# A change to a kernel

A Trainium2 kernel in raw Bass. Each change is traced through the code before it is run; then its result is given, and at the end why.

## The inputs

From the reference program:

~~~python
D_MODEL = 2048
BATCH = 1
SEQ = 256
DEPTH = 1
D_MIX = D_MODEL
D_CONF = D_MIX // 2
D_SC = D_MIX - D_CONF
CONF_KERNEL = 31
SC_KERNEL = 3
D_IN_PROJ = 2 * D_CONF + 3 * D_SC
PEER_HEADS = 8
N_KEYS = 128
N_EXPERTS = N_KEYS * N_KEYS
D_KEY = 256
D_HALF = D_KEY // 2
TOPK_HALF = 16
TOPK = 16
TOKEN_BLOCK = 128
LN_EPS = 1e-5
DEEPNORM_ALPHA = (2.0 * DEPTH) ** 0.25
DEEPNORM_BETA = (8.0 * DEPTH) ** -0.25
kernel_name = 'hybrid_conformer_shortconv_peer_layer'
_drawn_inputs = setup_inputs
def setup_inputs(seed: int = 0) -> dict:
    key = jax.random.key(seed)
    ks = jax.random.split(key, 20)
    f32 = jnp.float32
    L = DEPTH
    def nrm(k, shape, scale):
        return jax.random.normal(k, shape, f32) * scale
    return {
        'x': jax.random.normal(ks[0], (BATCH, SEQ, D_MODEL), f32),
        'w_in': nrm(ks[1], (L, D_MODEL, D_IN_PROJ), D_MODEL ** -0.5),
        'b_in': nrm(ks[2], (L, D_IN_PROJ), 0.02),
        'conf_conv_w': nrm(ks[3], (L, CONF_KERNEL, D_CONF), CONF_KERNEL ** -0.5),
        'conf_conv_b': nrm(ks[4], (L, D_CONF), 0.02),
        'conf_ln_g': 1.0 + nrm(ks[5], (L, D_CONF), 0.02),
        'conf_ln_b': nrm(ks[6], (L, D_CONF), 0.02),
        'sc_conv_w': nrm(ks[7], (L, SC_KERNEL, D_SC), SC_KERNEL ** -0.5),
        'sc_conv_b': nrm(ks[8], (L, D_SC), 0.02),
        'w_out': nrm(ks[9], (L, D_MIX, D_MODEL), D_MIX ** -0.5 * DEEPNORM_BETA),
        'b_out': nrm(ks[10], (L, D_MODEL), 0.02),
        'ln1_g': 1.0 + nrm(ks[11], (L, D_MODEL), 0.02),
        'ln1_b': nrm(ks[12], (L, D_MODEL), 0.02),
        'w_q': nrm(ks[13], (L, D_MODEL, PEER_HEADS * D_KEY), D_MODEL ** -0.5),
        'sub_keys': nrm(ks[14], (L, PEER_HEADS, 2, N_KEYS, D_HALF), D_HALF ** -0.5),
        'peer_u': nrm(ks[15], (L, N_EXPERTS, D_MODEL), D_MODEL ** -0.5),
        'peer_v': nrm(ks[16], (L, N_EXPERTS, D_MODEL), DEEPNORM_BETA),
        'ln2_g': 1.0 + nrm(ks[17], (L, D_MODEL), 0.02),
        'ln2_b': nrm(ks[18], (L, D_MODEL), 0.02),
    }
def setup_inputs(seed=0):
    import zlib
    import numpy as np
    out = dict(_drawn_inputs(seed))
    spreads = {}
    factors = {'conf_ln_g': 2.901, 'conf_ln_b': 3.508, 'sc_conv_b': 2.734, 'ln2_g': 2.826, 'ln2_b': 2.842}
    for name, (base, spread) in spreads.items():
        noise = np.random.default_rng([zlib.crc32(name.encode()), seed]).standard_normal(out[name].shape)
        drawn = base * np.exp(spread * noise) if base else spread * noise
        out[name] = __import__('jax').numpy.asarray(drawn.astype(out[name].dtype))
    for name, factor in factors.items():
        out[name] = (out[name] * factor).astype(out[name].dtype)
    return out
~~~

## The kernel

This version passes the check below. Parts that the changes do not touch are left out, as marked.

~~~python
import concourse.bass as bass
from concourse import mybir
from contextlib import ExitStack
P = 128
T = 256
TB = T // P
D = 2048
KT = D // P
HALF = KT // 2
CONF_TILES = 8
SC_TILES = 8
TAPS = 31
SC_TAPS = 3
HEADS = 8
TOPK = 16
N_KEYS = 128
DCH = 512
NCH = D // DCH
GROUP = 4
GROUPS = N_KEYS // GROUP
QUARTER = 32
GROUPS_Q = QUARTER // GROUP
BATCH = 8
PARTS = 3
ALPHA = 2.0 ** 0.25
EPS = 1e-5
RAW = 4
SPLIT = 4
LEAD = 3
HLEAD = LEAD + 1
AHEAD = 6
UP_FIRST = 12
UP_LOOPS = 6
UP_BATCHES = 3
U_CONF = 0
U_SC = U_CONF + 2 * 2 * CONF_TILES
U_OUT = U_SC + 3 * 2 * SC_TILES
U_Q = U_OUT + NCH * HALF
U_PRE = U_Q + 2 * 2 * HEADS
U_MAIN = U_PRE + AHEAD * GROUP * 2
STEP = 4
GSTEP = GROUP * STEP
U_TAIL = U_MAIN + (GROUPS - AHEAD) * GSTEP
U_END = U_TAIL + AHEAD * 2 * GROUP
PC_B = 0
PC_CW = PC_B + 2 * CONF_TILES + 3 * SC_TILES
PC_CB = PC_CW + CONF_TILES * TAPS
PC_LG = PC_CB + CONF_TILES
PC_LB = PC_LG + CONF_TILES
PC_SW = PC_LB + CONF_TILES
PC_SB = PC_SW + SC_TILES * SC_TAPS
PC_END = PC_SB + SC_TILES
def build(nc, x_t, x_nat, w_in, w_out, w_q, u_w, v_w, params, sub_keys, b_out, ln1_g, ln1_b, ln2_g, ln2_b, out):
# ... lines 54 to 57 left out
    ALU = mybir.AluOpType
    ACT = mybir.ActivationFunctionType
    AX = mybir.AxisListType
    ds = bass.ds
    ctx = ExitStack()
    with ctx:
        def sb(name, shape, dt, where=ctx):
            return where.enter_context(nc.sbuf_tensor(name, shape, dt))
        def sem(name):
            return ctx.enter_context(nc.semaphore(name))
# ... lines 68 to 73 left out
        iota = sb("iota", [P, P], f32)
# ... lines 75 to 108 left out
        route = ExitStack()
# ... lines 110 to 114 left out
        hidx = [sb(f"hidx{i}", [P, TB, TOPK], u32, route) for i in range(2)]
        cv = sb("cv", [P, TB, TOPK], f32, route)
        cidx = sb("cidx", [P, TB, TOPK], u32, route)
        hidx_f = sb("hidx_f", [P, TB, 2 * HEADS, TOPK], f32, route)
        tv = sb("tv", [P, TB, HEADS, TOPK], f32, route)
        tci = sb("tci", [P, TB, HEADS, TOPK], u32, route)
        tab_u = sb("tab_u", [P, 2, TB, HEADS, TOPK], u32, route)
        tab_f = sb("tab_f", [P, 2, TB, HEADS, TOPK], f32, route)
        eq = [sb(f"eq{i}", [P, HEADS, TOPK, TOPK], f32, route) for i in range(2)]
        sel = sb("sel", [P, 3, TB, HEADS, TOPK], f32, route)
        ssum = sb("ssum", [P, TB, HEADS], f32, route)
        route.close()
# ... lines 127 to 129 left out
        bank = [ctx.enter_context(nc.psum_tensor(f"bank{i}", [P, DCH], f32)) for i in range(8)]
# ... lines 131 to 144 left out
        iota_done = sem("iota_done")
# ... lines 146 to 171 left out
        x1lo_done = sem("x1lo_done")
# ... lines 173 to 175 left out
        rt = sem("rt")
# ... lines 177 to 195 left out
        out_done = sem("out_done")
        block = ctx.enter_context(nc.Block())
        PER_HEAD = 2 * 11 + 2 + 12
        def place(m):
            q = m // (T // BATCH) if isinstance(m, int) else 0
            return QUARTER * q, BATCH * m - T * q
        def wait_lo(engine, u, slot_u):
            engine.wait_ge(lo_odd if slot_u % 2 else lo_even, u + (1 if slot_u % 2 else 2))
        @block.sync
        def _(sp):
            def load(slot, src, u=None):
                if u is not None:
                    wait_lo(sp, u - RAW, slot)
                sp.dma_start(raw[:, slot, :], src).then_inc(raw_in[slot], 16)
            def load_x(c):
                sp.dma_start(xt_raw[:, 4 * c:4 * c + 4, :], x_t[:, 4 * c:4 * c + 4, :]).then_inc(xt_in[c], 16)
# ... lines 212 to 219 left out
            def stream(src, base, first, end):
                with sp.Fori(first // RAW, end // RAW) as i:
                    for s in range(RAW):
                        load(s, src[RAW * i + s], base + RAW * i + s)
            stream(w_in, 0, RAW, 4 * RAW)
            sp.dma_start(acc[:, :, :], x_nat.rearrange("(b p) d -> p b d", p=P)).then_inc(xn_in, 16)
            stream(w_in, 0, 4 * RAW, 7 * RAW)
            sp.dma_start(bo[:, :], b_out.to_broadcast([P, D])).then_inc(bo_in, 16)
            stream(w_in, 0, 7 * RAW, 10 * RAW)
            sp.dma_start(keys[:, :], sub_keys).then_inc(keys_in, 16)
            stream(w_in, 0, 10 * RAW, U_OUT)
            stream(w_out, U_OUT, 0, U_Q - U_OUT)
            for dst, src in ((ln_g, ln1_g), (ln_b, ln1_b)):
                sp.dma_start(dst, src.to_broadcast([P, D])).then_inc(ln1_in, 16)
            stream(w_q, U_Q, 0, U_PRE - U_Q)
            stream(u_w, U_PRE, 0, U_MAIN - U_PRE)
# ... lines 236 to 243 left out
            for dst, src in ((ln2g, ln2_g), (ln2b, ln2_b)):
                sp.dma_start(dst, src.to_broadcast([P, D])).then_inc(ln2_in, 16)
            for d in range(NCH):
                for b in range(TB):
# ... lines 248 to 252 left out
        def _(pool):
            nc.gpsimd.iota(iota[:, :], [[1, P]], base=0, channel_multiplier=0,
                           allow_small_or_imprecise_dtypes=True).then_inc(iota_done, 1)
            pool.wait_ge(iota_done, 1)
            nc.gpsimd.tensor_copy(iota_t[:, :, :], iota[:, :].unsqueeze(2).to_broadcast([P, P, BATCH]))\
                .then_inc(iota_done, 1)
            nc.gpsimd.memset(ident[:, :], 0.0).then_inc(pool_done, 1)
            nc.gpsimd.memset(ones[:, :], 1.0 / (CONF_TILES * P)).then_inc(pool_done, 1)
# ... lines 261 to 271 left out
        def _(act):
            act.dma_start(prm[:, :], params).then_inc(prm_in, 16)
            def hi(u, slot_u):
                act.wait_ge(raw_in[slot_u % RAW], 16 // RAW * (u - slot_u % RAW) + 16)
                if not isinstance(u, int) or u >= SPLIT:
                    act.wait_ge(used, USED0 + u - (SPLIT - 1))
                nc.scalar.activation(w_hi[slot_u % SPLIT][:, :], raw[:, slot_u % RAW, :], ACT.Copy).then_inc(hi_done, 1)
            def x_hi(c):
                act.wait_ge(xt_in[c], 16)
                nc.scalar.activation(xt_hi[:, 4 * c:4 * c + 4, :], xt_raw[:, 4 * c:4 * c + 4, :],
                                     ACT.Copy).then_inc(xhi_done, 1)
# ... lines 283 to 319 left out
            def stream_hi(first, n):
                for u in range(first, first + n):
                    hi(u, u)
# ... lines 323 to 347 left out
            with act.Fori(0, HEADS // 2) as i:
                for b in range(4):
# ... lines 350 to 355 left out
                    hi(u + HLEAD + 1, U_Q + 2 * b + HLEAD + 1)
            def gelu(c, bank_no, u_next, again=True):
                act.wait_ge(used, USED0 + u_next)
                if again:
                    act.wait_ge(clo_done, c - AHEAD * GROUP + 1)
                nc.scalar.activation(stash[:, ds(c % (AHEAD * GROUP), 1), :].rearrange("p a t -> p (a t)"),
                                     bank[bank_no][:, 0:T], ACT.Gelu).then_inc(gelu_done, 1)
            def gates_out(m, slot, t0, b):
                act.wait_ge(g_done, m + 1)
                nc.scalar.activation(gates[:, ds(slot, QUARTER), ds(t0, BATCH)].rearrange("p e t -> p t e"),
                                     bank[2 + b][:, :].rearrange("p (t w e) -> p t w e", w=2, e=QUARTER)[:, :, 0, :],
                                     ACT.Copy).then_inc(gates_up, 1)
            def coef_hi(c, r, j):
                act.wait_ge(cf_done, c + 1)
                nc.scalar.activation(c_hi[r][:, j, :],
                                     stash[:, ds(c % (AHEAD * GROUP), 1), :].rearrange("p a t -> p (a t)"),
                                     ACT.Copy).then_inc(chi_done, 1)
            for c in range(UP_FIRST):
                stream_hi(U_PRE + 2 * c + HLEAD, 2)
                if c == 3:
                    act.wait_ge(rt_exp_in, 1)
                    nc.scalar.activation(sel[:, 2], sel[:, 2], ACT.Exp).then_inc(rt_exp, 1)
                gelu(c, c % 2, U_PRE + 2 * c + 2, False)
            act.wait_ge(sel_tr, 1)
            nc.scalar.activation(gate_t[:, 0, :], bank[5][:, 0:T], ACT.Copy).then_inc(tabs_copied, 1)
            def up_pair(i):
                u = U_PRE + 2 * UP_FIRST + 4 * i
                ur = U_PRE + 2 * UP_FIRST
                for b in range(2):
                    m = 2 * UP_BATCHES * i + UP_BATCHES * b
                    for s in range(2):
                        hi(u + 2 * b + HLEAD + s, ur + 2 * b + HLEAD + s)
                    for r in range(UP_BATCHES):
                        gates_out(m + r, *place(m + r), (b * UP_BATCHES + r) % 2)
                    gelu(UP_FIRST + 2 * i + b, b, u + 2 * b + 2, False)
            with act.Fori(0, UP_LOOPS - 1) as i:
                up_pair(i)
            up_pair(UP_LOOPS - 1)
            for c in range(GROUP):
                coef_hi(c, 0, c)
            def group(g, par, ups, builds):
                for j in range(GROUP):
                    if ups:
                        u, ur = U_MAIN + GSTEP * g + STEP * j, U_MAIN + STEP * j
                    else:
                        u, ur = U_TAIL + 2 * GROUP * (g - GROUPS + AHEAD) + 2 * j, U_TAIL + 2 * j
                    if not (isinstance(g, int) and g == GROUPS - 1):
                        coef_hi(GROUP * (g + 1) + j, (par + 1) % 2, j)
                    n = STEP if ups else 2
                    for s in range(n):
                        if s == n - 1 and builds:
                            m = GROUP * (g + 1) + j + T // BATCH
                            gates_out(m, QUARTER * (((g + 1) // GROUPS_Q + 1) % 2),
                                      BATCH * (GROUP * ((g + 1) % GROUPS_Q) + j), j % 2)
                        if not (isinstance(u, int) and u + HLEAD + s >= U_END):
                            hi(u + HLEAD + s, ur + HLEAD + s)
                    if ups:
                        gelu(GROUP * (g + AHEAD) + j, j % 2, u + STEP)
# ... lines 414 to 428 left out
        def _(dve):
            tt = nc.vector.tensor_tensor
            ts = nc.vector.tensor_scalar
            stt = nc.vector.scalar_tensor_tensor
            def lo(u, slot_u):
                if slot_u % 2 == 0:
                    dve.wait_ge(hi_done, u + 1)
                    tt(w_lo[slot_u % SPLIT][:, :], raw[:, slot_u % RAW, :], w_hi[slot_u % SPLIT][:, :].bitcast(f32),
                       ALU.subtract).then_inc(lo_even, 2)
            def stream_lo(first, n):
                for u in range(first, first + n):
                    lo(u, u)
# ... lines 441 to 443 left out
            def x_lo(c):
                dve.wait_ge(xhi_done, c + 1)
                tt(xt_lo[:, 4 * c:4 * c + 4, :], xt_raw[:, 4 * c:4 * c + 4, :],
                   xt_hi[:, 4 * c:4 * c + 4, :].bitcast(f32), ALU.subtract).then_inc(xlo_done, 1)
# ... lines 448 to 453 left out
            def tap(t, k, first_wait):
                a = apad[:, ds(t, 1), k:k + T]
                w = prm[:, ds(PC_CW + TAPS * t + k, 1)]
                s = cacc[:, k % 2, ds(t, 1), :]
                dve.wait_ge(taps_done, TAPS0 + first_wait)
                if k == 0:
                    i = ts(s, a, w, prm[:, ds(PC_CB + t, 1)], ALU.mult, ALU.add)
                elif k == 1:
                    i = ts(s, a, w, None, ALU.mult)
                else:
                    i = stt(s, a, w, s, ALU.mult, ALU.add)
                i.then_inc(taps_done, 1)
            def layer_norm(count, g, b_, done):
                n = [count]
                def link(ins):
                    n[0] += 1
                    ins.then_inc(ln_chain, 1)
# ... lines 471 to 478 left out
                def centre(d, b):
                    sl = slice(d * DCH, (d + 1) * DCH)
                    link(stt(acc[:, b, sl], acc[:, b, sl], mv[:, b, 0:1], g[:, sl], ALU.subtract, ALU.mult))
                    return n[0]
# ... lines 483 to 487 left out
                for k, (d, b) in enumerate(chunks):
# ... lines 489 to 491 left out
                    dve.wait_ge(ln_chain, max(ready[k], r))
                    stt(acc[:, b, sl], acc[:, b, sl], rstd[:, b, :], b_[:, sl], ALU.mult, ALU.add).then_inc(done, 1)
                    if done is x1_done and k >= 2:
                        x1_lo(k - 2)
# ... lines 496 to 498 left out
            def x1_lo(n):
                k4, b = 4 * (n // TB), n % TB
                dve.wait_ge(x1hi_done, n + 1)
                tt(xt_lo[:, k4:k4 + 4, b * P:(b + 1) * P], bank[n][:, :].rearrange("p (k t) -> p k t", t=P),
                   xt_hi[:, k4:k4 + 4, b * P:(b + 1) * P].bitcast(f32), ALU.subtract).then_inc(x1lo_done, 1)
            H1 = 14
            stream_lo(U_CONF + LEAD, 4)
            with dve.Fori(0, CONF_TILES // 2) as i:
                for b in range(2):
# ... lines 508 to 510 left out
                    stt(apad[:, ds(t, 1), TAPS - 1:TAPS - 1 + T].rearrange("p a t -> p (a t)"), bank[b][:, 0:T],
                        prm[:, ds(PC_B + 2 * t, 1)], sig[:, b, :], ALU.add, ALU.mult).then_inc(glu_done, 1)
                    dve.wait_ge(glu_done, GLU0 + t + 1)
                    for s in range(4):
# ... lines 515 to 519 left out
            for b in range(TB):
                stt(acc[:, b, :], acc[:, b, :], ALPHA, bo[:, :], ALU.mult, ALU.add).then_inc(xres_done, 1)
                stream_lo(U_SC + LEAD + 4 + b, 1)
            T1 = H1 * CONF_TILES
            H2 = TAPS - H1
            LO_AT = (1, 4, 7, 10, 13, H2 - 1)
            MIX_AT = 9
# ... lines 527 to 559 left out
            dve.wait_ge(taps_done, TAPS0 + T1 + H2 * CONF_TILES)
            tt(cacc[:, 0, :, :], cacc[:, 0, :, :], cacc[:, 1, :, :], ALU.add).then_inc(cconv_done, 1)
            stream_lo(o + 6, 3)
            dve.wait_ge(mean_done, 1)
# ... lines 564 to 572 left out
            tt(cacc[:, 0, :, :], cacc[:, 0, :, :], lnt[:, 0, :].unsqueeze(1).to_broadcast([P, CONF_TILES, T]),
               ALU.mult).then_inc(cnorm_done, 1)
            stream_lo(o + 13, 1)
            for h in range(2):
# ... lines 577 to 581 left out
            for d in range(NCH):
# ... lines 583 to 586 left out
                for b in range(TB):
                    sl = acc[:, b, d * DCH:(d + 1) * DCH]
                    tt(sl, y_banks[d][b][:, :], sl, ALU.add).then_inc(ln_chain, 1)
                for b in range(TB):
                    dve.wait_ge(ln_chain, 2 * TB * d + b + 1)
# ... lines 592 to 596 left out
            NEG = -3.0e38
            def top16(src, rest, v, idx, first):
                steps = [
                    lambda b: nc.vector.max(v(b, 0), src(b)),
                    lambda b: nc.vector.max_index(idx(b, 0), v(b, 0), src(b)),
                    lambda b: nc.vector.match_replace(rest(b), v(b, 0), src(b), NEG),
                    lambda b: nc.vector.max(v(b, 1), rest(b)),
                    lambda b: nc.vector.max_index(idx(b, 1), v(b, 1), rest(b)),
                ]
                needs = [None, 0, 0, 2, 3]
                for n, step in enumerate(steps):
                    for b in range(TB):
                        if needs[n] is not None:
                            dve.wait_ge(rt, first + 2 * needs[n] + b + 1)
                            dve.nop(nofuse=True)
                        step(b).then_inc(rt, 1)
            dve.wait_ge(iota_done, 2)
            dve.wait_ge(x1lo_done, 8)
            nc.vector.memset(ssum[:, :, :], 0.0).then_inc(rt, PER_HEAD)
            with dve.Fori(0, HEADS // 2) as i:
                for b4 in range(4):
                    u = U_Q + 8 * i + 2 * b4 + LEAD
                    t = 4 * i + b4
                    h = 2 * i + b4 // 2
                    r0 = PER_HEAD * (h + 1) + 11 * (b4 % 2)
                    for s in range(2):
                        lo(u + s, U_Q + 2 * b4 + LEAD + s)
                    dve.wait_ge(s_ready, SC0 + t + 1)
                    dve.nop(nofuse=True)
                    top16(lambda b: bank[2 + b4 % 2][:, b * P:(b + 1) * P],
                          lambda b: srest[:, b, :],
                          lambda b, e: hv[b4 % 2][:, b, 8 * e:8 * e + 8],
                          lambda b, e: hidx[b4 % 2][:, b, 8 * e:8 * e + 8], r0)
                    dve.wait_ge(rt, r0 + 10)
                    nc.vector.tensor_copy(hidx_f[:, :, ds(t, 1), :].rearrange("p b a k -> p b (a k)"),
                                          hidx[b4 % 2][:, :, :]).then_inc(rt, 1)
                    if b4 % 2:
                        r1 = PER_HEAD * (h + 1) + 22
                        dve.wait_ge(rt, r1)
                        for b in range(TB):
                            tt(cand[:, b, :, :],
                               hv[0][:, b, :].unsqueeze(2).to_broadcast([P, TOPK, TOPK]),
                               hv[1][:, b, :].unsqueeze(1).to_broadcast([P, TOPK, TOPK]), ALU.add).then_inc(rt, 1)
                        dve.wait_ge(rt, r1 + 2)
                        dve.nop(nofuse=True)
                        top16(lambda b: cand[:, b, :, :].rearrange("p a k -> p (a k)"),
                              lambda b: crest[:, b, :],
                              lambda b, e: cv[:, b, 8 * e:8 * e + 8],
                              lambda b, e: cidx[:, b, 8 * e:8 * e + 8], r1 + 2)
                        dve.wait_ge(rt, r1 + 12)
                        nc.vector.tensor_copy(tv[:, :, ds(h, 1), :].rearrange("p b a k -> p b (a k)"),
                                              cv[:, :, :]).then_inc(rt, 1)
                        nc.vector.tensor_copy(tci[:, :, ds(h, 1), :].rearrange("p b a k -> p b (a k)"),
                                              cidx[:, :, :]).then_inc(rt, 1)
            R = [PER_HEAD * (HEADS + 1)]
            def link(ins):
                R[0] += 1
                ins.then_inc(rt, 1)
            stream_lo(U_PRE + LEAD, 1)
            dve.wait_ge(rt, R[0])
            tt(sel[:, 2], tv[:, :, :, :], tv[:, :, :, 0:1].to_broadcast([P, TB, HEADS, TOPK]),
               ALU.subtract).then_inc(rt_exp_in, 1)
            link(nc.vector.tensor_single_scalar(tab_u[:, 0], tci[:, :, :, :], 4, ALU.logical_shift_right))
            link(nc.vector.tensor_single_scalar(tab_u[:, 1], tci[:, :, :, :], 15, ALU.bitwise_and))
            dve.wait_ge(rt, R[0])
            link(nc.vector.tensor_copy(tab_f[:, :, :, :, :], tab_u[:, :, :, :, :]))
            stream_lo(U_PRE + LEAD + 1, 1)
            dve.wait_ge(rt, R[0])
            n_eq = 0
            lo_next = U_PRE + LEAD + 2
            for half in range(2):
                for b in range(TB):
                    e = eq[n_eq % 2]
                    n_eq += 1
                    mine = hidx_f[:, b, :, :].rearrange("p (h two) k -> p h two k", two=2)[:, :, half, :]
                    link(tt(e[:, :, :, :], tab_f[:, half, b].unsqueeze(3).to_broadcast([P, HEADS, TOPK, TOPK]),
                            iota[:, 0:TOPK].unsqueeze(1).unsqueeze(1).to_broadcast([P, HEADS, TOPK, TOPK]),
                            ALU.is_equal))
                    stream_lo(lo_next, 1)
                    dve.wait_ge(rt, R[0])
                    link(tt(e[:, :, :, :], e[:, :, :, :], mine.unsqueeze(2).to_broadcast([P, HEADS, TOPK, TOPK]),
                            ALU.mult))
                    stream_lo(lo_next + 1, 1)
                    dve.wait_ge(rt, R[0])
                    link(nc.vector.tensor_reduce(sel[:, half, b], e[:, :, :, :], AX.X, ALU.add))
                    lo_next += 2
            dve.wait_ge(rt_exp, 1)
            link(nc.vector.tensor_reduce(ssum[:, :, :], sel[:, 2], AX.X, ALU.add))
            stream_lo(lo_next, 1)
            dve.wait_ge(rt, R[0])
            link(nc.vector.reciprocal(ssum[:, :, :], ssum[:, :, :]))
            stream_lo(lo_next + 1, 1)
            dve.wait_ge(rt, R[0])
            tt(sel[:, 2], sel[:, 2], ssum[:, :, :].unsqueeze(3).to_broadcast([P, TB, HEADS, TOPK]),
               ALU.mult).then_inc(sel_done, 1)
            lo_next += 2
            stream_lo(lo_next, U_PRE + 2 * UP_FIRST + LEAD - lo_next)
            dve.wait_ge(sel_tr, 1)
            nc.vector.tensor_copy(tab1[:, :], bank[4][:, 0:T]).then_inc(tabs_done, 1)
            nc.vector.tensor_copy(tab2[:, :], bank[4][:, T:2 * T]).then_inc(tabs_done, 1)
            dve.wait_ge(tabs_copied, 1)
            tt(gate_r[:, :], bank[5][:, 0:T], gate_t[:, 0, :], ALU.subtract).then_inc(tabs_done, 1)
            dve.wait_ge(tabs_done, 3)
            nc.vector.tensor_copy(gate_t[:, 1, :], gate_r[:, :]).then_inc(tabs_done, 1)
            dve.wait_ge(tabs_done, 4)
            tt(gate_t[:, 2, :], gate_r[:, :], gate_t[:, 1, :], ALU.subtract).then_inc(tabs_done, 1)
            dve.wait_ge(tabs_done, 5)
            def onehot2(m, key0, t0):
                if not (isinstance(m, int) and m == 0):
                    dve.wait_ge(oh_chain, m)
                tt(oh2[:, :, :], iota_t[:, ds(key0, QUARTER), :],
                   tab2[:, ds(t0, BATCH)].unsqueeze(1).to_broadcast([P, QUARTER, BATCH]), ALU.is_equal)\
                    .then_inc(oh_first, 1)
            def onehot1(m, t0, b):
                if not (isinstance(m, int) and m < 2):
                    dve.wait_ge(g_done, m - 1)
                tt(oh1[b][:, :, :], iota_t[:, :, :],
                   tab1[:, ds(t0, BATCH)].unsqueeze(1).to_broadcast([P, P, BATCH]), ALU.is_equal).then_inc(oh_done, 1)
            def gated(m, t0, b):
                dve.wait_ge(oh_first, m + 1)
                tt(oh2g[b][:, :, :, :], oh2[:, :, :].unsqueeze(1).to_broadcast([P, PARTS, QUARTER, BATCH]),
                   gate_t[:, :, ds(t0, BATCH)].unsqueeze(2).to_broadcast([P, PARTS, QUARTER, BATCH]),
                   ALU.mult).then_inc(oh_chain, 1)
            def build(m, key0, t0, b):
                onehot2(m, key0, t0)
                onehot1(m, t0, b)
                gated(m, t0, b)
            def gates_add(m, slot, t0, b):
                dve.wait_ge(gates_up, m + 1)
                sl = gates[:, ds(slot, QUARTER), ds(t0, BATCH)].rearrange("p e t -> p t e")
                tt(sl, bank[2 + b][:, :].rearrange("p (t w e) -> p t w e", w=2, e=QUARTER)[:, :, 1, :], sl,
                   ALU.add).then_inc(gates_done, 1)
            build(0, 0, 0, 0)
            build(1, 0, BATCH, 1)
            last = (GROUPS_Q + 1) * GROUP
            def up_pair(i):
                u = U_PRE + 2 * UP_FIRST + 4 * i + LEAD
                ur = U_PRE + 2 * UP_FIRST + LEAD
                for r in range(2 * UP_BATCHES):
                    m = 2 * UP_BATCHES * i + r
                    if r % UP_BATCHES < 2:
                        s = 2 * (r // UP_BATCHES) + r % UP_BATCHES
                        lo(u + s, ur + s)
                    gates_add(m, *place(m), r % 2)
                    if not isinstance(m, int) or m + 2 < last:
                        slot, t0 = place(m + 2)
                        build(m + 2, slot, t0, r % 2)
            with dve.Fori(0, UP_LOOPS - 1) as i:
                up_pair(i)
            up_pair(UP_LOOPS - 1)
            def stashed(c):
                return stash[:, ds(c % (AHEAD * GROUP), 1), :].rearrange("p a t -> p (a t)")
            def coef(c, slot, gates_needed):
                dve.wait_ge(gelu_done, c + 1)
                dve.wait_ge(gates_done, GATES0 + gates_needed)
                tt(stashed(c), stashed(c), gates[:, ds(slot, 1), :].rearrange("p a t -> p (a t)"),
                   ALU.mult).then_inc(cf_done, 1)
            def coef_lo(c, r, j):
                dve.wait_ge(chi_done, c + 1)
                tt(c_lo[r][:, j, :], stashed(c), c_hi[r][:, j, :].bitcast(f32), ALU.subtract).then_inc(clo_done, 1)
            dve.wait_ge(xres_done, 3)
            for c in range(GROUP):
                coef(c, c, T // BATCH)
            for c in range(GROUP):
                coef_lo(c, 0, c)
            def add_v(u_next, c, b2):
                dve.wait_ge(used, USED0 + u_next)
                for b in range(TB):
                    sl = acc[:, b, c * DCH:(c + 1) * DCH]
                    i = tt(sl, bank[4 + 2 * (b2 % 2) + b][:, :], sl, ALU.add)
                i.then_inc(acc_done, 1)
            def group(g, par, ups, builds):
                more = not (isinstance(g, int) and g == GROUPS - 1)
                for j in range(GROUP):
                    if ups:
                        u, ur = U_MAIN + GSTEP * g + STEP * j, U_MAIN + STEP * j
                    else:
                        u, ur = U_TAIL + 2 * GROUP * (g - GROUPS + AHEAD) + 2 * j, U_TAIL + 2 * j
                    m = GROUP * (g + 1) + j + T // BATCH
                    t0 = BATCH * (GROUP * ((g + 1) % GROUPS_Q) + j)
                    slot = QUARTER * (((g + 1) // GROUPS_Q + 1) % 2)
                    c = GROUP * (g + 1) + j
                    def split(s):
                        if not (isinstance(u, int) and u + LEAD + s >= U_END):
                            lo(u + LEAD + s, ur + LEAD + s)
                    if more:
                        coef(c, GROUP * ((g + 1) % (2 * GROUPS_Q)) + j, (T // BATCH) * ((g + 1) // GROUPS_Q + 1))
                    if builds:
                        onehot2(m, QUARTER * ((g + 1) // GROUPS_Q + 1), t0)
                    split(0)
                    if more:
                        coef_lo(c, (par + 1) % 2, j)
                    if builds:
                        onehot1(m, t0, j % 2)
                    split(1)
                    if builds:
                        gated(m, t0, j % 2)
                    if ups:
                        split(2)
                    add_v(u + 2, j, j)
                    if ups:
                        split(3)
                    if builds:
                        gates_add(m, slot, t0, j % 2)
# ... lines 801 to 818 left out
        def _(pe):
            mm = nc.tensor.matmul
            def stationary_unit(u, slot_u, half, dst):
                wait_lo(pe, u, slot_u)
                hi_w, lo_w = w_hi[slot_u % SPLIT], w_lo[slot_u % SPLIT]
                for k in range(HALF):
                    kk = HALF * half + k
                    sl = slice(k * P, (k + 1) * P)
                    st, en = half == 0 and k == 0, half == 1 and k == HALF - 1
                    mm(dst, hi_w[:, sl], xt_hi[:, kk, :], start=st, stop=False)
                    mm(dst, hi_w[:, sl], xt_lo[:, kk, :], start=False, stop=False)
                    i = mm(dst, lo_w[:, sl], xt_hi[:, kk, :], start=False, stop=en)
                i.then_inc(used, 1)
# ... lines 832 to 840 left out
            with pe.Fori(0, SC_TILES // 4) as i:
                for b in range(4):
# ... lines 843 to 846 left out
                    for w in range(3):
                        for h in range(2):
                            n = 6 * b + 2 * w + h
                            stationary_unit(U_SC + 24 * i + n, U_SC + n, h, bank[2 * w + b % 2][:, 0:T])
            def out_units(u0, k0, d, first, last):
                for n in range(4):
                    wait_lo(pe, u0 + n, u0 + n)
# ... lines 854 to 891 left out
            pe.wait_ge(keys_in, 16)
            def scores(t, b4, h_pair):
                pe.wait_ge(qt_done, t + 1)
                pe.wait_ge(rt, PER_HEAD * (2 * h_pair + b4 // 2) + 11 * (b4 % 2) + 6)
                for b in range(TB):
                    i = mm(bank[2 + b4 % 2][:, b * P:(b + 1) * P], q_t[b4 % 2][:, b * P:(b + 1) * P],
                           keys[:, ds(N_KEYS * t, N_KEYS)], start=True, stop=True)
                i.then_inc(s_ready, 1)
            with pe.Fori(0, HEADS // 2) as i:
                for b4 in range(4):
                    t = 4 * i + b4
                    n = 2 * b4
                    if b4 == 0:
                        pe.wait_ge(x1lo_done, 4)
                    stationary_unit(U_Q + 8 * i + n, U_Q + n, 0, bank[b4 % 2][:, 0:T])
                    if b4 == 0:
                        pe.wait_ge(x1lo_done, 8)
                    if b4:
                        scores(t - 1, b4 - 1, i)
                    stationary_unit(U_Q + 8 * i + n + 1, U_Q + n + 1, 1, bank[b4 % 2][:, 0:T])
                scores(4 * i + 3, 3, i)
            def up(c, c_ring, u, ur, between=None):
                if not (isinstance(c, int) and c < 2):
                    pe.wait_ge(gelu_done, c - 1)
                for h in range(2):
                    stationary_unit(u + h, ur + h, h, bank[c_ring % 2][:, 0:T])
                    if h == 0 and between:
                        between()
# ... lines 920 to 927 left out
            i.then_inc(sel_tr, 1)
            def gate_batch(m, b):
                pe.wait_ge(oh_done, m + 1)
                pe.wait_ge(oh_chain, m + 1)
                if not (isinstance(m, int) and m < 2):
                    pe.wait_ge(gates_done, GATES0 + m - 1)
                for t in range(BATCH):
                    mm(bank[2 + b][:, 2 * t * QUARTER:2 * (t + 1) * QUARTER], oh1[b][:, :, t],
                       oh2g[b][:, 0:2, :, t].rearrange("p w e -> p (w e)"), start=True, stop=False)
                    i = mm(bank[2 + b][:, 2 * t * QUARTER:(2 * t + 1) * QUARTER], oh1[b][:, :, t],
                           oh2g[b][:, 2, :, t], start=False, stop=True)
                i.then_inc(g_done, 1)
            def up_pair(i):
                for b in range(2):
                    m = 2 * UP_BATCHES * i + UP_BATCHES * b
                    up(UP_FIRST + 2 * i + b, b, U_PRE + 2 * UP_FIRST + 4 * i + 2 * b, U_PRE + 2 * UP_FIRST + 2 * b,
                       lambda: gate_batch(m, b * UP_BATCHES % 2))
                    for r in range(1, UP_BATCHES):
                        gate_batch(m + r, (b * UP_BATCHES + r) % 2)
            with pe.Fori(0, UP_LOOPS - 1) as i:
                up_pair(i)
            up_pair(UP_LOOPS - 1)
            def down(n, par, j, u, ur, free):
                if free:
                    pe.wait_ge(acc_done, n - 1)
                for h in range(2):
                    wait_lo(pe, u + h, ur + h)
                    hi_w, lo_w = w_hi[(ur + h) % SPLIT], w_lo[(ur + h) % SPLIT]
                    for e in range(2):
                        w1, w2 = hi_w[:, e * DCH:(e + 1) * DCH], lo_w[:, e * DCH:(e + 1) * DCH]
                        for b in range(TB):
                            dst = bank[4 + 2 * (j % 2) + b][:, :]
                            a1 = c_hi[par][:, 2 * h + e, b * P:(b + 1) * P]
                            a2 = c_lo[par][:, 2 * h + e, b * P:(b + 1) * P]
                            mm(dst, a1, w1, start=h == 0 and e == 0, stop=False)
                            mm(dst, a1, w2, start=False, stop=False)
                            i = mm(dst, a2, w1, start=False, stop=h == 1 and e == 1)
                    i.then_inc(used, 1)
            def group(g, par, ups, builds):
                first = isinstance(g, int) and g == 0
                for j in range(GROUP):
                    if ups:
                        u, ur = U_MAIN + GSTEP * g + STEP * j, U_MAIN + STEP * j
                    else:
                        u, ur = U_TAIL + 2 * GROUP * (g - GROUPS + AHEAD) + 2 * j, U_TAIL + 2 * j
                    if j == 0:
                        pe.wait_ge(clo_done, GROUP * (g + 1))
                    down(GROUP * g + j, par % 2, j, u, ur, not (first and j < 2))
                    if ups:
                        up(GROUP * (g + AHEAD) + j, j, u + 2, ur + 2,
                           (lambda: gate_batch(GROUP * (g + 1) + j + T // BATCH, j % 2)) if builds else None)
            group(0, 0, True, True)
            with pe.Fori(0, 11) as p:
                for b in range(2):
# ... lines 982 to 989 left out
_OUT_SHAPE = (1, T, D)
def kernel(**inputs):
# ... lines 992 to 998 left out
    def stationary_units(w):
        n = w.shape[1] // P
        return w.reshape(2, HALF, P, n, P).transpose(3, 0, 2, 1, 4)
# ... lines 1002 to 1027 left out
    for name, value in laid.items():
        value = _np.ascontiguousarray(value)
        arrays[f"in_{name}_dram"] = value
        args.append(nc.dram_tensor(f"in_{name}_dram", value.shape, _mybir.dt.from_np(value.dtype),
                                   kind="ExternalInput").ap())
    args.append(nc.dram_tensor("out_dram", _OUT_SHAPE[1:], _mybir.dt.float32, kind="ExternalOutput").ap())
# ... lines 1034 to 1037 left out
~~~

## The check

Each version is built for the chip and then run in the instruction-level simulator with its race detector on. The run must end, and the outputs must be finite and agree with the reference within bounds. A version can fail by a data race, a semaphore race, a deadlock, NaN or inf, wrong values, a read of memory that it has not written, or a refusal by the build. The simulator fills memory that was never written with NaN and refuses most reads of bytes that still belong to an earlier tile.

## Change 1, to the kernel above

~~~diff
--- before.py
+++ after.py
@@ -29,9 +29,8 @@
 LEAD = 3
 HLEAD = LEAD + 1
 AHEAD = 6
-UP_FIRST = 12
-UP_LOOPS = 6
-UP_BATCHES = 3
+UP_FIRST = 8
+UP_LOOPS = 8
 U_CONF = 0
 U_SC = U_CONF + 2 * 2 * CONF_TILES
 U_OUT = U_SC + 3 * 2 * SC_TILES
@@ -115,12 +114,13 @@
         hidx = [sb(f"hidx{i}", [P, TB, TOPK], u32, route) for i in range(2)]
         cv = sb("cv", [P, TB, TOPK], f32, route)
         cidx = sb("cidx", [P, TB, TOPK], u32, route)
-        hidx_f = sb("hidx_f", [P, TB, 2 * HEADS, TOPK], f32, route)
+        hidx_f = sb("hidx_f", [P, TB, 2 * HEADS, TOPK], bf16, route)
         tv = sb("tv", [P, TB, HEADS, TOPK], f32, route)
         tci = sb("tci", [P, TB, HEADS, TOPK], u32, route)
         tab_u = sb("tab_u", [P, 2, TB, HEADS, TOPK], u32, route)
-        tab_f = sb("tab_f", [P, 2, TB, HEADS, TOPK], f32, route)
-        eq = [sb(f"eq{i}", [P, HEADS, TOPK, TOPK], f32, route) for i in range(2)]
+        tab_f = sb("tab_f", [P, 2, TB, HEADS, TOPK], bf16, route)
+        iota16 = sb("iota16", [P, TOPK, TOPK], bf16, route)
+        eq = [sb(f"eq{i}", [P, HEADS, TOPK, TOPK], bf16, route) for i in range(2)]
         sel = sb("sel", [P, 3, TB, HEADS, TOPK], f32, route)
         ssum = sb("ssum", [P, TB, HEADS], f32, route)
         route.close()
@@ -196,9 +196,15 @@
         out_done = sem("out_done")
         block = ctx.enter_context(nc.Block())
         PER_HEAD = 2 * 11 + 2 + 12
-        def place(m):
-            q = m // (T // BATCH) if isinstance(m, int) else 0
-            return QUARTER * q, BATCH * m - T * q
+        def batches(g, j):
+            if isinstance(g, int) and g == 0:
+                for r in range(2):
+                    n = 2 * j + r
+                    yield n + T // BATCH, QUARTER, QUARTER, BATCH * n, n % 2
+            else:
+                q = (g + 1) // GROUPS_Q + 1
+                n = GROUP * ((g + 1) % GROUPS_Q) + j
+                yield GROUP * (g + 1) + j + T // BATCH, QUARTER * q, QUARTER * (q % 2), BATCH * n, j % 2
         def wait_lo(engine, u, slot_u):
             engine.wait_ge(lo_odd if slot_u % 2 else lo_even, u + (1 if slot_u % 2 else 2))
         @block.sync
@@ -378,19 +384,15 @@
                 gelu(c, c % 2, U_PRE + 2 * c + 2, False)
             act.wait_ge(sel_tr, 1)
             nc.scalar.activation(gate_t[:, 0, :], bank[5][:, 0:T], ACT.Copy).then_inc(tabs_copied, 1)
-            def up_pair(i):
-                u = U_PRE + 2 * UP_FIRST + 4 * i
-                ur = U_PRE + 2 * UP_FIRST
-                for b in range(2):
-                    m = 2 * UP_BATCHES * i + UP_BATCHES * b
-                    for s in range(2):
-                        hi(u + 2 * b + HLEAD + s, ur + 2 * b + HLEAD + s)
-                    for r in range(UP_BATCHES):
-                        gates_out(m + r, *place(m + r), (b * UP_BATCHES + r) % 2)
-                    gelu(UP_FIRST + 2 * i + b, b, u + 2 * b + 2, False)
-            with act.Fori(0, UP_LOOPS - 1) as i:
-                up_pair(i)
-            up_pair(UP_LOOPS - 1)
+            with act.Fori(0, UP_LOOPS) as i:
+                u = U_PRE + 2 * UP_FIRST + 4 * i + HLEAD
+                ur = U_PRE + 2 * UP_FIRST + HLEAD
+                for n in range(4):
+                    m = 4 * i + n
+                    hi(u + n, ur + n)
+                    if n % 2:
+                        gelu(UP_FIRST + 2 * i + n // 2, n // 2, u - HLEAD + n + 1, False)
+                    gates_out(m, 0, BATCH * m, n % 2)
             for c in range(GROUP):
                 coef_hi(c, 0, c)
             def group(g, par, ups, builds):
@@ -404,9 +406,8 @@
                     n = STEP if ups else 2
                     for s in range(n):
                         if s == n - 1 and builds:
-                            m = GROUP * (g + 1) + j + T // BATCH
-                            gates_out(m, QUARTER * (((g + 1) // GROUPS_Q + 1) % 2),
-                                      BATCH * (GROUP * ((g + 1) % GROUPS_Q) + j), j % 2)
+                            for m, _, slot, t0, r in batches(g, j):
+                                gates_out(m, slot, t0, r)
                         if not (isinstance(u, int) and u + HLEAD + s >= U_END):
                             hi(u + HLEAD + s, ur + HLEAD + s)
                     if ups:
@@ -612,21 +613,22 @@
                         step(b).then_inc(rt, 1)
             dve.wait_ge(iota_done, 2)
             dve.wait_ge(x1lo_done, 8)
+            stream_lo(U_Q + LEAD, 6 - LEAD)
+            nc.vector.tensor_copy(iota16[:, :, :], iota[:, 0:TOPK].unsqueeze(2).to_broadcast([P, TOPK, TOPK]))\
+                .then_inc(iota_done, 1)
             nc.vector.memset(ssum[:, :, :], 0.0).then_inc(rt, PER_HEAD)
             with dve.Fori(0, HEADS // 2) as i:
                 for b4 in range(4):
-                    u = U_Q + 8 * i + 2 * b4 + LEAD
                     t = 4 * i + b4
                     h = 2 * i + b4 // 2
                     r0 = PER_HEAD * (h + 1) + 11 * (b4 % 2)
-                    for s in range(2):
-                        lo(u + s, U_Q + 2 * b4 + LEAD + s)
                     dve.wait_ge(s_ready, SC0 + t + 1)
                     dve.nop(nofuse=True)
                     top16(lambda b: bank[2 + b4 % 2][:, b * P:(b + 1) * P],
                           lambda b: srest[:, b, :],
                           lambda b, e: hv[b4 % 2][:, b, 8 * e:8 * e + 8],
                           lambda b, e: hidx[b4 % 2][:, b, 8 * e:8 * e + 8], r0)
+                    lo(U_Q + 8 * i + 2 * b4 + 6, U_Q + 2 * b4 + 6)
                     dve.wait_ge(rt, r0 + 10)
                     nc.vector.tensor_copy(hidx_f[:, :, ds(t, 1), :].rearrange("p b a k -> p b (a k)"),
                                           hidx[b4 % 2][:, :, :]).then_inc(rt, 1)
@@ -652,7 +654,10 @@
             def link(ins):
                 R[0] += 1
                 ins.then_inc(rt, 1)
-            stream_lo(U_PRE + LEAD, 1)
+            lo_next = [U_PRE + 6]
+            def lo_even_unit():
+                lo(lo_next[0], lo_next[0])
+                lo_next[0] += 2
             dve.wait_ge(rt, R[0])
             tt(sel[:, 2], tv[:, :, :, :], tv[:, :, :, 0:1].to_broadcast([P, TB, HEADS, TOPK]),
                ALU.subtract).then_inc(rt_exp_in, 1)
@@ -660,37 +665,43 @@
             link(nc.vector.tensor_single_scalar(tab_u[:, 1], tci[:, :, :, :], 15, ALU.bitwise_and))
             dve.wait_ge(rt, R[0])
             link(nc.vector.tensor_copy(tab_f[:, :, :, :, :], tab_u[:, :, :, :, :]))
-            stream_lo(U_PRE + LEAD + 1, 1)
+            lo_even_unit()
             dve.wait_ge(rt, R[0])
-            n_eq = 0
-            lo_next = U_PRE + LEAD + 2
-            for half in range(2):
-                for b in range(TB):
-                    e = eq[n_eq % 2]
-                    n_eq += 1
-                    mine = hidx_f[:, b, :, :].rearrange("p (h two) k -> p h two k", two=2)[:, :, half, :]
-                    link(tt(e[:, :, :, :], tab_f[:, half, b].unsqueeze(3).to_broadcast([P, HEADS, TOPK, TOPK]),
-                            iota[:, 0:TOPK].unsqueeze(1).unsqueeze(1).to_broadcast([P, HEADS, TOPK, TOPK]),
-                            ALU.is_equal))
-                    stream_lo(lo_next, 1)
-                    dve.wait_ge(rt, R[0])
-                    link(tt(e[:, :, :, :], e[:, :, :, :], mine.unsqueeze(2).to_broadcast([P, HEADS, TOPK, TOPK]),
-                            ALU.mult))
-                    stream_lo(lo_next + 1, 1)
-                    dve.wait_ge(rt, R[0])
-                    link(nc.vector.tensor_reduce(sel[:, half, b], e[:, :, :, :], AX.X, ALU.add))
-                    lo_next += 2
+            dve.wait_ge(iota_done, 3)
+            decodes = [(half, b) for half in range(2) for b in range(TB)]
+            def matches(n):
+                half, b = decodes[n]
+                link(tt(eq[n % 2][:, :, :, :], tab_f[:, half, b].unsqueeze(2).to_broadcast([P, HEADS, TOPK, TOPK]),
+                        iota16[:, :, :].unsqueeze(1).to_broadcast([P, HEADS, TOPK, TOPK]), ALU.is_equal))
+            matches(0)
+            for n, (half, b) in enumerate(decodes):
+                e = eq[n % 2]
+                mine = hidx_f[:, b, :, :].rearrange("p (h two) k -> p h two k", two=2)[:, :, half, :]
+                if n % 2:
+                    lo_even_unit()
+                dve.wait_ge(rt, R[0])
+                link(tt(e[:, :, :, :], e[:, :, :, :], mine.unsqueeze(3).to_broadcast([P, HEADS, TOPK, TOPK]),
+                        ALU.mult))
+                if n % 2 == 0:
+                    lo_even_unit()
+                product = R[0]
+                if n + 1 < len(decodes):
+                    matches(n + 1)
+                dve.wait_ge(rt, product)
+                link(nc.vector.tensor_reduce(sel[:, half, b], e[:, :, :, :].rearrange("p h j k -> p h k j"),
+                                             AX.X, ALU.add))
+                if n == 2:
+                    lo_even_unit()
             dve.wait_ge(rt_exp, 1)
             link(nc.vector.tensor_reduce(ssum[:, :, :], sel[:, 2], AX.X, ALU.add))
-            stream_lo(lo_next, 1)
             dve.wait_ge(rt, R[0])
             link(nc.vector.reciprocal(ssum[:, :, :], ssum[:, :, :]))
-            stream_lo(lo_next + 1, 1)
+            lo_even_unit()
             dve.wait_ge(rt, R[0])
             tt(sel[:, 2], sel[:, 2], ssum[:, :, :].unsqueeze(3).to_broadcast([P, TB, HEADS, TOPK]),
                ALU.mult).then_inc(sel_done, 1)
-            lo_next += 2
-            stream_lo(lo_next, U_PRE + 2 * UP_FIRST + LEAD - lo_next)
+            while lo_next[0] < U_PRE + 2 * UP_FIRST + LEAD:
+                lo_even_unit()
             dve.wait_ge(sel_tr, 1)
             nc.vector.tensor_copy(tab1[:, :], bank[4][:, 0:T]).then_inc(tabs_done, 1)
             nc.vector.tensor_copy(tab2[:, :], bank[4][:, T:2 * T]).then_inc(tabs_done, 1)
@@ -728,22 +739,18 @@
                    ALU.add).then_inc(gates_done, 1)
             build(0, 0, 0, 0)
             build(1, 0, BATCH, 1)
-            last = (GROUPS_Q + 1) * GROUP
-            def up_pair(i):
+            with dve.Fori(0, UP_LOOPS) as i:
                 u = U_PRE + 2 * UP_FIRST + 4 * i + LEAD
                 ur = U_PRE + 2 * UP_FIRST + LEAD
-                for r in range(2 * UP_BATCHES):
-                    m = 2 * UP_BATCHES * i + r
-                    if r % UP_BATCHES < 2:
-                        s = 2 * (r // UP_BATCHES) + r % UP_BATCHES
-                        lo(u + s, ur + s)
-                    gates_add(m, *place(m), r % 2)
-                    if not isinstance(m, int) or m + 2 < last:
-                        slot, t0 = place(m + 2)
-                        build(m + 2, slot, t0, r % 2)
-            with dve.Fori(0, UP_LOOPS - 1) as i:
-                up_pair(i)
-            up_pair(UP_LOOPS - 1)
+                for n in range(4):
+                    m = 4 * i + n
+                    lo(u + n, ur + n)
+                    gates_add(m, 0, BATCH * m, n % 2)
+                    if n < 2:
+                        build(m + 2, 0, BATCH * (m + 2), n % 2)
+                    else:
+                        nxt = m + 2
+                        build(nxt, QUARTER * (nxt // (T // BATCH)), BATCH * (nxt % (T // BATCH)), n % 2)
             def stashed(c):
                 return stash[:, ds(c % (AHEAD * GROUP), 1), :].rearrange("p a t -> p (a t)")
             def coef(c, slot, gates_needed):
@@ -772,17 +779,29 @@
                         u, ur = U_MAIN + GSTEP * g + STEP * j, U_MAIN + STEP * j
                     else:
                         u, ur = U_TAIL + 2 * GROUP * (g - GROUPS + AHEAD) + 2 * j, U_TAIL + 2 * j
-                    m = GROUP * (g + 1) + j + T // BATCH
-                    t0 = BATCH * (GROUP * ((g + 1) % GROUPS_Q) + j)
-                    slot = QUARTER * (((g + 1) // GROUPS_Q + 1) % 2)
                     c = GROUP * (g + 1) + j
+                    turn = list(batches(g, j)) if builds else []
+                    if isinstance(g, int) and g == 0:
+                        coef(c, GROUP + j, T // BATCH)
+                        lo(u + LEAD, ur + LEAD)
+                        coef_lo(c, 1, j)
+                        for s in range(1, 3):
+                            lo(u + LEAD + s, ur + LEAD + s)
+                        add_v(u + 2, j, j)
+                        for m, key0, slot, t0, r in turn:
+                            gates_add(m, slot, t0, r)
+                            if m + 2 < 2 * GROUP + T // BATCH:
+                                build(m + 2, key0, t0 + 2 * BATCH, r)
+                        lo(u + LEAD + 3, ur + LEAD + 3)
+                        continue
+                    m, key0, slot, t0, r = turn[0] if builds else (None,) * 5
                     def split(s):
                         if not (isinstance(u, int) and u + LEAD + s >= U_END):
                             lo(u + LEAD + s, ur + LEAD + s)
                     if more:
                         coef(c, GROUP * ((g + 1) % (2 * GROUPS_Q)) + j, (T // BATCH) * ((g + 1) // GROUPS_Q + 1))
                     if builds:
-                        onehot2(m, QUARTER * ((g + 1) // GROUPS_Q + 1), t0)
+                        onehot2(m, key0, t0)
                     split(0)
                     if more:
                         coef_lo(c, (par + 1) % 2, j)
@@ -897,19 +916,19 @@
                     i = mm(bank[2 + b4 % 2][:, b * P:(b + 1) * P], q_t[b4 % 2][:, b * P:(b + 1) * P],
                            keys[:, ds(N_KEYS * t, N_KEYS)], start=True, stop=True)
                 i.then_inc(s_ready, 1)
-            with pe.Fori(0, HEADS // 2) as i:
+            def q_tiles(i, last):
                 for b4 in range(4):
-                    t = 4 * i + b4
                     n = 2 * b4
-                    if b4 == 0:
-                        pe.wait_ge(x1lo_done, 4)
-                    stationary_unit(U_Q + 8 * i + n, U_Q + n, 0, bank[b4 % 2][:, 0:T])
-                    if b4 == 0:
-                        pe.wait_ge(x1lo_done, 8)
-                    if b4:
-                        scores(t - 1, b4 - 1, i)
                     stationary_unit(U_Q + 8 * i + n + 1, U_Q + n + 1, 1, bank[b4 % 2][:, 0:T])
-                scores(4 * i + 3, 3, i)
+                    if not (last and b4 == 3):
+                        stationary_unit(U_Q + 8 * i + n + 2, U_Q + n + 2, 0, bank[(b4 + 1) % 2][:, 0:T])
+                    scores(4 * i + b4, b4, i)
+            pe.wait_ge(x1lo_done, 4)
+            stationary_unit(U_Q, U_Q, 0, bank[0][:, 0:T])
+            pe.wait_ge(x1lo_done, 8)
+            with pe.Fori(0, HEADS // 2 - 1) as i:
+                q_tiles(i, False)
+            q_tiles(HEADS // 2 - 1, True)
             def up(c, c_ring, u, ur, between=None):
                 if not (isinstance(c, int) and c < 2):
                     pe.wait_ge(gelu_done, c - 1)
@@ -937,16 +956,11 @@
                     i = mm(bank[2 + b][:, 2 * t * QUARTER:(2 * t + 1) * QUARTER], oh1[b][:, :, t],
                            oh2g[b][:, 2, :, t], start=False, stop=True)
                 i.then_inc(g_done, 1)
-            def up_pair(i):
+            with pe.Fori(0, UP_LOOPS) as i:
                 for b in range(2):
-                    m = 2 * UP_BATCHES * i + UP_BATCHES * b
                     up(UP_FIRST + 2 * i + b, b, U_PRE + 2 * UP_FIRST + 4 * i + 2 * b, U_PRE + 2 * UP_FIRST + 2 * b,
-                       lambda: gate_batch(m, b * UP_BATCHES % 2))
-                    for r in range(1, UP_BATCHES):
-                        gate_batch(m + r, (b * UP_BATCHES + r) % 2)
-            with pe.Fori(0, UP_LOOPS - 1) as i:
-                up_pair(i)
-            up_pair(UP_LOOPS - 1)
+                       lambda: gate_batch(4 * i + 2 * b, 0))
+                    gate_batch(4 * i + 2 * b + 1, 1)
             def down(n, par, j, u, ur, free):
                 if free:
                     pe.wait_ge(acc_done, n - 1)
@@ -973,9 +987,12 @@
                     if j == 0:
                         pe.wait_ge(clo_done, GROUP * (g + 1))
                     down(GROUP * g + j, par % 2, j, u, ur, not (first and j < 2))
+                    turn = list(batches(g, j)) if builds else []
+                    if len(turn) == 2:
+                        gate_batch(turn[0][0], turn[0][4])
                     if ups:
                         up(GROUP * (g + AHEAD) + j, j, u + 2, ur + 2,
-                           (lambda: gate_batch(GROUP * (g + 1) + j + T // BATCH, j % 2)) if builds else None)
+                           (lambda: gate_batch(turn[-1][0], turn[-1][4])) if builds else None)
             group(0, 0, True, True)
             with pe.Fori(0, 11) as p:
                 for b in range(2):
~~~

### Trace

1. Hunks in order.
- Constants: `UP_FIRST` 12→8, `UP_LOOPS` 6→8, `UP_BATCHES` removed.
- Buffers: `hidx_f`, `tab_f`, `eq` become bf16; `iota16` [P,16,16] bf16 is new.
- `place` becomes `batches(g, j)`.
- ACT: one loop of 8 replaces `up_pair`; group 0 calls `gates_out` twice per `j`.
- DVE: `lo` moved in the query loop; `iota16` copy with a third `iota_done`; decode reordered as [h, j, k]; new up loop; special group 0.
- PE: `q_tiles` puts the next tile's first half before `scores`; new up loop; two `gate_batch` calls per `j` in group 0.

2. Values in the narrow buffers. `tab_f` holds 0..15, `hidx_f` holds 0..127, and `eq` holds 0, 1 or one such index. All are exact in bf16. The reduce writes `sel`, which stays f32, and it sums one nonzero term, so neither rounding nor low-precision accumulation arises. The operands are SBUF tensors on VectorE. The route region shrinks: each `eq` goes from 8192 to 4096 bytes and `iota16` adds 512.

3. Decode shapes. `tab_f[...].unsqueeze(2)` varies with k, and `iota16[j,k]` equals j by `iota[:, 0:TOPK].unsqueeze(2)`. `mine.unsqueeze(3)` varies with j. So e[h,j,k] = (tab[h,k]==j)·idx[h,j], and the view "p h k j" with AX.X sums over j. The result is idx[h, tab[h,k]], as before.

4. Is `iota16` written before it is read, and over dead bytes? Its copy follows `iota_done` 2 and `x1lo_done` 8, the same guards as the passing `ssum` memset. Its reader is behind `dve.wait_ge(iota_done, 3)`. The third increment comes from DVE after its own wait for 2, so it cannot satisfy that earlier wait.

5. Does `matches(n+1)` overwrite `eq` while reduce(n-1) reads it? At trip n=1, R already counts matches(1) and reduce(0); `dve.wait_ge(rt, R[0])` before the multiply covers both. Only afterwards does matches(2) write `eq[0]`. Reduce(1) waits for `product`, taken right after the multiply's link. Matches(2) adds a later count, but all these increments come from the strict-FIFO DVE stream, and count `product` is reached only after the multiply's. The write/read pair is ordered.

6. Even units of `lo`: U_Q=112, U_PRE=144, U_MAIN=192. `stream_lo(115,3)` handles 116. The loop handles 118 at t=0 up to 112+24+6+6=148 at t=15. `lo_next` begins at 150. Calls are one after `tab_f`, one each at n=0 and n=1, two at n=2, one at n=3, one after the reciprocal: seven, 150..162. The while test is 164<163, false. The up loop covers 163+4i+n, giving 164..194; group 0 gives 196, 198 and onward. No unit is skipped or repeated, and slots agree modulo 4.

7. Can the query phase hang? At trip t, `lo(118+2t)` needs hi, which needs unit 114+2t finished. PE runs 113+2t, 114+2t, then `scores(t)`; DVE has already waited for `s_ready` t+1. Unit 114+2t itself needs its `lo`, issued at DVE trip t-2, or before the loop for 116. At t=15, `lo(148)` needs unit 144, which PE runs after `scores(15)`; that waits for rt from the previous head only, and lo(144) was issued at t=13. The part of the ACT loop not printed cannot be checked line by line, but its visible last hi is unit 117+2t, needing 113+2t, which PE reaches before `scores(t)`.

8. Does early writing of tile t+1 collide with evacuation? Bank (t+1)%2 held tile t-1; `scores(t-1)` waited `qt_done` t earlier on PE. For tile 1, bank 1's earlier reader is `x1_lo(1)`, covered by `x1lo_done` 8. Could `q_t` be overwritten early? `scores(t-1)` still precedes unit 113+2t, so completion of tile t still implies it has finished. Score banks keep their rt+6 wait.

9. Pre-phase. ACT at c=3 issues hi(154), hi(155), then waits `rt_exp_in`, which DVE signals before lo(150). hi(154) needs unit 150, whose lo precedes any wait for `rt_exp`. At c=7 hi(162), hi(163) need units 158, 159. lo(162) follows exp. There is no cycle here. PE's line using `UP_FIRST` and the transposes are left out.

10. Up loop. i=0: PE runs 160, batch 0, 161, batch 1, 162, batch 2, 163, batch 3. ACT does hi(164) after 160, copies batch 0, hi(165) after 161, gelu 8, batch 1, and so on. DVE adds 0, builds 2, does lo(164), adds 1, builds 3. Batch 2 needs add 0 and build 2; batch 3 needs add 1. i=4 repeats with batches 16..19, slot 0, columns 128..159. i=7: batches 28..31, and `nxt` 32, 33 give key 32, columns 0 and 8. Total 32 adds, precisely what the first `coef` needs. Gelu reaches c=23.

11. Group 0. `batches(0,j)` yields m=32..39, slot 32, t0=0..56. Builds 34..39 come from `m + 2 < 40`, with t0+16. Group 1 continues at m=40, n=8, t0=64. Each parity matches its bank.

12. Does delayed `lo(u+6)` in group 0 hang anything? With u=192: PE runs 192, 193, batch 32, 194, batch 33, 195. lo(194) came from the up loop. ACT hi(198) needs 194 done, then copies 32 and 33; DVE adds 32, builds 34, adds 33, builds 35, then does lo(198), first needed at j=1. Unit 196's lo was issued earlier in j=0. At j=3, m=38, 39 finish with no build left, and lo(210) follows. All waits point backwards.

13. Reuse in group 0: build(34) waits `g_done` 33, so `oh1[0]` and `oh2g[0]` are free; `oh_chain` 34 frees `oh2`; batch 34 waits for add 32 before rewriting bank 2. The copies write slots 32..63 while `coef` reads slots 4..7. Disjoint.

14. Are the overlaid buffers allocated after `route.close()` safe? Their declarations are left out. Route reads finish before `sel_done`, and the consumers printed start behind `sel_tr`. Whether an unprinted line names `UP_BATCHES`, or `bf16` is defined, cannot be seen; nothing printed uses the removed names.

15. Weighing: every count and bank closed. The riskiest new access is PE's write of tile t+1 before `scores(t)`, closed by `pe.wait_ge(qt_done, t + 1)` of the previous trip. The forecast is that the version passes.

Verdict before the run: it passes the check (chance of passing: 85 in 100).

### Result

The version passed the check.

## Why change 1 passed

A near version deadlocked:

~~~text
DeadlockException: Deadlock detected!
simulate(): machine quiescent with 45 timeline(s) still parked — deadlock:
  core 0 I-11706: parked on SemWait { wait: SyncWait { sync_type: semaphore, id: 105, ant_name: Some("lo_even"), wait_mode: sem_ge_reg, wait_value: None, wait_reg: Some("SP_tmp_365") }, receive_overhead_ns: 0 }
  core 0 I-1256: parked on SemWait { wait: SyncWait { sync_type: semaphore, id: 163, ant_name: Some("cf_done"), wait_mode: sem_ge_imm, wait_value: Some(5), wait_reg: None }, receive_overhead_ns: 8 }
[cut]
~~~

From that version to this one:

~~~diff
--- before.py
+++ after.py
@@ -783,15 +783,14 @@
                     turn = list(batches(g, j)) if builds else []
                     if isinstance(g, int) and g == 0:
+                        coef(c, GROUP + j, T // BATCH)
+                        lo(u + LEAD, ur + LEAD)
+                        coef_lo(c, 1, j)
+                        for s in range(1, 3):
+                            lo(u + LEAD + s, ur + LEAD + s)
+                        add_v(u + 2, j, j)
                         for m, key0, slot, t0, r in turn:
                             gates_add(m, slot, t0, r)
-                            if m + 2 < GROUP * 2 + T // BATCH:
+                            if m + 2 < 2 * GROUP + T // BATCH:
                                 build(m + 2, key0, t0 + 2 * BATCH, r)
-                            if r == 0:
-                                lo(u + LEAD, ur + LEAD)
-                                coef(c, GROUP + j, T // BATCH)
-                        for s in range(1, 3):
-                            lo(u + LEAD + s, ur + LEAD + s)
-                        coef_lo(c, 1, j)
-                        add_v(u + 2, j, j)
                         lo(u + LEAD + 3, ur + LEAD + 3)
                         continue
~~~

The order in DVE's group 0 turn is the fragile place. ACT's turn starts with `coef_hi(GROUP * (g + 1) + j, ...)`. At j=0 that is c=4, which waits for `cf_done` 5. Only later in the same turn, at s=3, does ACT issue `gates_out` for batches 32 and 33, which raise `gates_up` to 33 and 34.

On DVE, `coef(c, GROUP + j, T // BATCH)` gives the fifth `cf_done`, and `gates_add(32)` waits for `gates_up` 33. The passing version issues `coef` first. Its waits, gelu 5 and the 32 adds of the up loop, are already met. `coef_lo` follows and feeds `clo_done`, then both adds.

The near version issued `gates_add` for r=0 before `coef`. DVE waited for a copy that ACT could issue only after `coef_hi(4)`, and ACT waited for the `coef` behind that add. The message names ACT's half: I-1256 on `cf_done`, value 5. SP's wait on `lo_even`, I-11706, is likely downstream, since the even units' `lo` stops with DVE. DVE's own wait falls in the cut part.

The rule comes from the code, with the Trainium skill's page on PSUM: ScalarE and VectorE queues are strict FIFO, so neither can pass its waiting instruction.

The trace in hindsight. The forecast was right, but the decisive line was not examined. One sentence of step 14 is false: "Route reads finish before `sel_done`". `sel` is itself a route buffer, `sel_done` only marks its last write, and the transposes, whose lines are left out, must read it between `sel_done` and `sel_tr`; the printed consumers are safe because they start behind `sel_tr`. Step 12 is the step on which group 0's liveness rests. It follows `hi`, copies, adds and builds, then ends "All waits point backwards" without naming `coef_hi(4)`, its wait for `cf_done` 5, or that `coef` precedes `gates_add(32)`. Step 13 uses `coef` only for slots 4..7. Step 15 picks the early tile write in the query phase as the riskiest access, while the near version failed in group 0.

Steps 7 and 9 rest partly on left-out ACT and PE lines, and step 14 mostly on left-out declarations. The result settles these for the simulator: no unprinted use of a removed name stopped the run, and no race or deadlock appeared there. It settles nothing about the chip.

To carry over. When a change reorders one engine's turn in a loop shared with another in-order engine, list both queues' waits and increments for the first trip in issue order, and check that each wait's producer does not sit behind a wait for something later in this queue. Here that means `coef` before `gates_add`, because ACT runs `coef_hi` before `gates_out`.
